# A change to a kernel

A Trainium2 kernel in raw Bass. Each change is traced through the code before it is run; then its result is given, and at the end why.

## The inputs

From the reference program:

~~~python
D_MODEL = 1024
BATCH = 1
SEQ = 256
DEPTH = 1
CHUNK = 64
Q_BLOCK = 128
EPS = 1e-6
FOX_HEADS = 4
FOX_DIM = 128
GDN_HEADS = 4
GDN_DK = 128
GDN_DV = 128
GDN_CONV = 4
SB_HEADS = 4
SB_DIM = 128
MEM_TOKENS = 256
MEM_HEADS = 4
MEM_DIM = 128
D_FF = 2816
FFN_CONV = 3
N_BRANCH = 3
FOX_W = FOX_HEADS * FOX_DIM
GDN_KW = GDN_HEADS * GDN_DK
GDN_VW = GDN_HEADS * GDN_DV
SB_W = SB_HEADS * SB_DIM
MEM_W = MEM_HEADS * MEM_DIM
IN_SPLITS = (
    FOX_W, FOX_W, FOX_W, FOX_HEADS,
    GDN_KW, GDN_KW, GDN_VW, GDN_HEADS, GDN_HEADS, GDN_VW,
    SB_W, SB_W, SB_W,
    N_BRANCH * D_MODEL,
)
N_IN = sum(IN_SPLITS)
RET_WIDTH = D_MODEL // 2
RET_HEADS = 4
RET_HEAD_DIM = RET_WIDTH // RET_HEADS
CONV_WIDTH = D_MODEL - RET_WIDTH
CONV_GROUPS = 8
CONV_K = 3
MIX_WIDTH = RET_WIDTH + CONV_WIDTH
IN_COLS = 4 * RET_WIDTH + 3 * CONV_WIDTH
CHUNK_2 = 128
ROPE_BASE = 10000.0
N_GROUPS = 8
EXPERTS_PER_GROUP = 8
N_EXPERTS = N_GROUPS * EXPERTS_PER_GROUP
TOP_K = 2
MOE_BLOCK = 128
def setup_inputs(seed=0):
    out = dict(first_inputs(seed))
    for name, value in second_inputs(seed + 1).items():
        if name != "x":
            out[name + "_2"] = value
    return out
def setup_inputs(seed=0):
    import zlib
    import numpy as np
    out = dict(_drawn_inputs(seed))
    spreads = {}
    factors = {'fox_qnorm': 5.192,
     'fox_knorm': 7.632,
     'gdn_onorm': 3.56,
     'gate_bias': 8.0,
     'norm_xq': 8.0,
     'norm_mem': 8.0,
     'mq_norm': 8.0,
     'mk_norm': 8.0,
     'ffn_conv_b': 4.565,
     'ret_gn_w_2': 5.577,
     'norm2_w_2': 3.207,
     'router_g_b_2': 8.0,
     'router_e_b_2': 8.0,
     'final_norm_w_2': 2.845}
    for name, (base, spread) in spreads.items():
        noise = np.random.default_rng([zlib.crc32(name.encode()), seed]).standard_normal(out[name].shape)
        drawn = base * np.exp(spread * noise) if base else spread * noise
        out[name] = __import__('jax').numpy.asarray(drawn.astype(out[name].dtype))
    for name, factor in factors.items():
        out[name] = (out[name] * factor).astype(out[name].dtype)
    return out
~~~

## The kernel

This version passes the check below. Parts that the changes do not touch are left out, as marked.

~~~python
from contextlib import ExitStack
import numpy as np
import concourse.bass as bass
from concourse import mybir
ALU = mybir.AluOpType
ACT = mybir.ActivationFunctionType
F32 = mybir.dt.float32
I32 = mybir.dt.int32
BF16 = mybir.dt.bfloat16
F32R = mybir.dt.float32r
AX = mybir.AxisListType.X
P = 128
T = 256
TT = T // P
D = 1024
DC = D // P
# ... lines 17 to 22 left out
GROUP = 4
NG = E // GROUP
MAXPASS = T // CAP
# ... lines 26 to 33 left out
def columns(*parts):
    at, n = {}, 0
    for name, width in parts:
        at[name] = slice(n, n + width)
        n += width
    return at, n
C1, NC1 = columns(("ident", P), ("ones", 256), ("inv1024", P), ("eps", 1), ("before", P), ("slots", CAP),
# ... lines 41 to 45 left out
SM, NSM = columns(("norm_mix", DC), ("norm_xq", DC), ("norm_mem", DC), ("norm_ffn", DC), ("norm1", DC),
                  ("norm2", DC), ("final", DC), ("fox_q", 1), ("fox_k", 1), ("gdn_o", 1), ("mq", 1), ("mk", 1),
                  ("ret_gn", H), ("gate_b", 3 * DC), ("gdn_conv", 48), ("ffn_conv", 6 * FC), ("ffn_b", 2 * FC),
                  ("conv2", 12), ("rows", 3))
UNITS = [f"{_w}{_u}" for _w in ("gq", "gk", "gv", "gz", "fq", "fk", "fv", "sq", "sk", "sv") for _u in range(2)]
for _b in "acb":
    UNITS += [f"g{_b}00", f"g{_b}01", f"o{_b}_0", f"g{_b}10", f"g{_b}11", f"o{_b}_1"]
UNITS += [f"{_w}{_u}" for _w in ("out0", "out1", "mk", "mq", "mv", "mo_") for _u in range(2)]
UNITS += ["U0", "U1"]
for _j in range(FC // 2):
# ... lines 56 to 62 stand in the diff
            if name not in sems:
                sems[name] = ctx.enter_context(nc.semaphore(name))
            return sems[name]
        WORDS = 57000
        arena_at = -(-nc.sbuf_base // 32) * 32
        arena = ctx.enter_context(nc.sbuf_tensor("arena", [P, WORDS], F32))
        psum = ctx.enter_context(nc.psum_tensor("psum", [P, 8, 512], F32))
        warm_out = ctx.enter_context(nc.sbuf_tensor("warm_out", [P, 16], F32))
        n_iter_i = ctx.enter_context(nc.sbuf_tensor("n_iter_i", [P, 1], I32))
        def half(v, w=T):
            return v.rearrange("p (a b) -> p a b", b=w)
        def placed(name, at, shape, dtype=F32):
            assert at + int(np.prod(shape)) <= WORDS, (name, at, shape)
            t = nc.alloc_sbuf_tensor_at(name, [P, *shape], dtype, offset=arena_at + 4 * at)
            return t[(slice(None),) * (1 + len(shape))]
        def rounded(name, at, *shape):
            return placed(name, at, shape, F32R)
        def carve(stage, at, *parts):
            tensors = {}
            for name, *shape in parts:
                tensors[name] = placed(f"{stage}_{name}", at, shape)
                at += int(np.prod(shape))
            return tensors, at
        A, FREE = carve("a", 0, ("gdn_qk", H, 2, T), ("gdn_v", H, T), ("kd", 2 * H, 2, P), ("k_in", 2 * H, P),
                        ("k_tail", 2 * H, P), ("eg", H, T))
        RING = FREE
        raw = carve("w", RING, ("raw", RAW, UNIT))[0]["raw"]
# ... lines 90 to 93 left out
        B, LATE = carve("all", RINGS_END, ("c1", NC1), ("sm", NSM), ("rb", 72), ("x", DC, T), ("h", DC, T), ("h_lo", DC, T),
                        ("sq", DC, T))
        c1, sm, rb, x, h, sq = (B[k] for k in ("c1", "sm", "rb", "x", "h", "sq"))
        H_AT = LATE - 3 * DC * T
        h_high, h_low = rounded("h_high", H_AT, DC, T), rounded("h_low", H_AT + DC * T, DC, T)
        AB, _ = carve("a", LATE, ("t", 2 * H, P), ("u", 2 * H, P), ("fox_q", H, T), ("fox_k", H, T), ("fox_v", TT, 512),
# ... lines 100 to 102 left out
        A["tmp"] = carve("a", _ - DC * ROWS_W, ("tmp", 512))[0]["tmp"]
        A["h"] = carve("a", LATE, ("h", DC, T))[0]["h"]
        A["lm"], A["xx"] = (half(sq[:, 4 * i:4 * i + 4, :].rearrange("p a b -> p (a b)"), P) for i in range(2))
        A["gsb"] = half(sq[:, 4:8, :].rearrange("p a b -> p (a b)"), 512)
        A["tmp2"] = carve("a", LATE, ("tmp2", 4, 512))[0]["tmp2"]
# ... lines 108 to 110 left out
        yb = rounded("yb_high", LATE + 9 * W4, H, T), rounded("yb_low", LATE + 8 * W4, H, T)
        A["mixed"] = carve("a", 0, ("mixed", DC, T))[0]["mixed"]
        mixed = rounded("mixed_high", 3 * W4, DC, T), rounded("mixed_low", 5 * W4, DC, T)
        M, _ = carve("m", LATE, ("mem", DC, T), ("hm_hi", DC, T), ("hm_lo", DC, T), ("q", H, T), ("k", H, T), ("v", TT, 512),
# ... lines 115 to 117 left out
        F, _ = carve("f", LATE + DC * T, ("y", 3, 2, T), ("sa", 3, T), ("act", 2, T), ("act_hi", 4, T), ("act_lo", 4, T),
# ... lines 119 to 122 left out
        R, _ = carve("r", LATE, ("cat", DC, T), ("q", H, T), ("k", H, T), ("kraw", H, T), ("v", TT, 512), ("qraw", H, T),
                     ("g", H, T), ("gb", H, T), ("gc", H, T), ("pt", 2, 384))
        R["c2"] = carve("r", 0, ("c2", NC2))[0]["c2"]
        cat = rounded("cat_high", LATE + 2 * W4, DC, T), rounded("cat_low", LATE + 4 * W4, DC, T)
        R_G = LATE + DC * T + 6 * W4
        R_END = -(-_ // 8) * 8
        r_gained = rounded("r_gained_high", R_G, DC, T), rounded("r_gained_low", R_END, DC, T)
        X, X_END = carve("x", LATE, ("lg", TT, 72), ("one_g", TT, 8), ("el", TT, E), ("r", TT, 64),
                     ("gate", TT, E), ("member", TT, E), ("rank", TT, E), ("htok", TT, D), ("s", TT, GROUP * CAP),
                     ("sg", TT, GROUP * P), ("xt", DC, P), ("sil", P), ("act", P), ("actT", P), ("yb", T),
                     ("scat", T), ("count", 80))
# ... lines 134 to 139 stand in the diff
            return c1[base:base + rows, s.start + lo:s.start + lo + n]
        def S_(name, i=0, base=0, rows=P):
            c = SM[name].start + i
            return sm[base:base + rows, c:c + 1]
        ident = C("ident")
        class Banks:
            def __init__(self, name, banks):
                self.banks, self.name, self.units = banks, name, {}
            def fill(self, pe, unit):
# ... lines 149 to 153 left out
                return psum[:, self.banks[b], :]
# ... lines 155 to 159 left out
            def wait(self, eng, unit):
                n = self.units[unit]
                eng.wait_ge(*self.full(unit))
                return psum[:, self.banks[n % len(self.banks)], :]
# ... lines 164 to 170 left out
        E_W, E_END = carve("e", 0, *((f"{nm}{b}", *shape) for b in range(2)
                                 for nm, shape in (("gu", (DC, 2, 512)), ("dn", (4, D)))))
        assert E_END == RINGS_END
        E_W["gu2"] = carve("e", X_END, ("gu2", DC, 2, 512))[0]["gu2"]
        E_W["dn2"] = carve("e", H_AT + DC * T, ("dn2", 4, D))[0]["dn2"]
        E_W["gu3_lo"] = carve("e", RINGS_END + C1_EARLY, ("gu3_lo", DC // 2, 2, 512))[0]["gu3_lo"]
        E_W["gu3_hi"] = carve("e", H_AT - DC * T, ("gu3_hi", DC // 2, 2, 512))[0]["gu3_hi"]
        E_W["dn3"] = carve("e", X_END + 2 * SLOT, ("dn3", 4, D))[0]["dn3"]
        expert_dn = [E_W[f"dn{j}"] for j in range(GROUP)]
# ... lines 180 to 196 left out
        NORMS = ("mix", "mem", "xq", "ffn", "n1", "n2", "final")
        def quarter(name, q):
            return 4 * NORMS.index(name) + q + 1
# ... lines 200 to 209 left out
        def _(pe):
# ... lines 211 to 218 left out
            def chunk_of(pair, *at):
                return [v[(slice(None), *at)] for v in pair]
            HI = (h_high, h_low)
            def split_input(name):
                return "input_low", lambda k: quarter(name, k // 2)
# ... lines 224 to 260 left out
            def mean_square(name, first=0, last=DC):
                ps = aux.fill(pe, f"ms_{name}") if first == 0 else psum[:, 4 + aux.units[f"ms_{name}"] % 4, :]
                for k in range(first, last):
                    pe.wait_ge(sem("squares"), quarter(name, k // 2))
# ... lines 265 to 343 left out
            def pv(name, hd, ready, pt, v):
                ps = aux.fill(pe, f"{name}{hd}")
                pe.wait_ge(sem(ready), hd + 1)
                mm(ps[:, 0:T], v[:, 0, hd * P:(hd + 1) * P], pt[:, hd % 2, 0:T], start=True, stop=False,
                   skip_group_check=True)
                aux.filled(mm(ps[:, P:T], v[:, 1, hd * P:(hd + 1) * P], pt[:, hd % 2, T:384], start=False, stop=True,
                              skip_group_check=True), f"{name}{hd}")
# ... lines 351 to 360 left out
            def sb_sums(hd):
# ... lines 362 to 367 left out
                mm(ps[:, T:384], C("tri"), lk[:, T:384], start=False, stop=True,
                   skip_group_check=True).then_inc(sem("sb_sum"), 1)
# ... lines 370 to 530 left out
            def up(c):
# ... lines 532 to 535 left out
                for g in range(2):
                    for k in range(DC):
                        chunk_ready(ready, k, seen)
                        last = product(ps[:, g, :], chunk_of(w, k, slice(g * P, (g + 1) * P)),
                                       chunk_of(f_gained if c < 2 else HI, k, slice(None)), k == 0, k == DC - 1)
# ... lines 541 to 547 left out
            def down(j):
                w = parts(f"D{j}", 2)
                ends = j == FC // 2 - 1
                steps = [(c, n) for c in range(2) for n in range(DC)]
                for c, n in sorted(steps, key=lambda step: step[1] // 2) if ends else steps:
                    if n == 0:
                        pe.wait_ge(sem("ffn_act"), 2 * j + c + 1)
                    last = product(down_ps[n // 2][:, n % 2, :], chunk_of(w, c, slice(n * P, (n + 1) * P)),
                                   chunk_of((act_high, act_low), (2 * j + c) % 4, slice(None)),
                                   j == 0 and c == 0 and n % 2 == 0, ends and c == 1, skip_group_check=True)
# ... lines 558 to 561 left out
                done[f"D{j}"] = aux.full("down3") if ends else (sem("ffn_act_used"), 2 * j + 2)
# ... lines 563 to 580 left out
            pe.wait_ge(sem("input_low"), quarter("n1", 3))
# ... lines 582 to 615 left out
            for t in range(TT):
                aux.filled(mm(router_ps[t], C("ones", 1, 0, P), rb[0:1, :], start=False, stop=True), f"router{t}")
            for t in range(TT):
                for hf in range(2):
                    ps = proj.fill(pe, f"htok{t}{hf}")
                    for i in range(4):
                        last = nc.tensor.transpose(ps[:, i * P:(i + 1) * P], h[:, 4 * hf + i, t * P:(t + 1) * P], ident)
# ... lines 623 to 630 stand in the diff
            ps = aux.fill(pe, "rank")
            mm(ps[:, 0:E], C("before"), X["member"][:, 0, :], start=True, stop=True)
            mm(ps[:, E:2 * E], C("ones", n=P), X["member"][:, 0, :], start=True, stop=False)
            mm(ps[:, E:2 * E], C("before"), X["member"][:, 1, :], start=False, stop=True)
            mm(ps[:, 2 * E:3 * E], C("ones", n=P), X["member"][:, 0, :], start=True, stop=False)
            aux.filled(mm(ps[:, 2 * E:3 * E], C("ones", n=P), X["member"][:, 1, :], start=False, stop=True), "rank")
            keep_x(2, 3)
            pe.wait_ge(sem("zeroed"), 1)
            pe.wait_ge(sem("ranked"), 1)
            pe.wait_ge(sem("n_iter"), 1)
            n_iter = pe.value_load(n_iter_i[0:1, 0:1], min_val=NG, max_val=NG * MAXPASS)
            def gate_up(i, j):
                pe.wait_ge(sem(f"gu_loaded{j}"), gu_landed(j, i))
                for k in range(DC):
                    for s in range(4):
                        last = mm(half(psum[32 * s:32 * s + 32, GU_BANK[j % 2], 0:256], P),
                                  X["xt"][:, k, CAP * j:CAP * (j + 1)],
                                  expert_gu(j, k)[:, :, s * P:(s + 1) * P], start=(k == 0), stop=(k == DC - 1))
                last.then_inc(sem("gate_up"), 1)
            with pe.Fori(0, n_iter) as i:
                pe.wait_ge(sem("placed"), i + 1)
                for c in range(DC):
                    for t in range(TT):
                        last = mm(psum[:, 4 + c // 4, (c % 4) * P:(c % 4 + 1) * P], X["htok"][:, t, c * P:(c + 1) * P],
# ... lines 655 to 660 left out
                gate_up(i, 0)
                gate_up(i, 1)
                for j in range(GROUP):
                    q = i * GROUP + (j + 1)
                    if j >= 2:
                        gate_up(i, j)
                    if j == 0:
                        pe.wait_ge(sem("places"), i + 1)
                    for t in range(TT):
                        last = nc.tensor.transpose(psum[:, 7, 256 + t * P:256 + (t + 1) * P],
                                                   X["sg"][:, t, j * P:(j + 1) * P], ident)
                    last.then_inc(sem("scatter"), 1)
                    pe.wait_ge(sem("e_act"), q)
                    nc.tensor.transpose(psum[:, GU_BANK[j % 2], 256:384], X["act"], ident).then_inc(sem("e_turned"), 1)
                    pe.wait_ge(sem("e_actT"), q)
                    pe.wait_ge(sem("scatter_kept"), q)
                    pe.wait_ge(sem(f"dn_loaded{j}"), (i + 1) * 16)
                    for c in range(4):
                        for s in range(4):
                            last = mm(psum[32 * s:32 * s + 32, 7, 0:256], X["actT"][:, CAP * c:CAP * (c + 1)],
# ... lines 681 to 699 stand in the diff
            ac = nc.scalar.activation
            def link(ins):
                chain[0] += 1
                ins.then_inc(sem("act_chain"), 1)
                act.wait_ge(sem("act_chain"), chain[0])
            warmed = [0]
            def warm(function):
                n = warmed[0]
                ac(warm_out[0:1, n:n + 1], c1[0:1, C1["eps"]], function)
                warmed[0] += 1
            def root(unit, out, n=T):
                ps = aux.wait(act, unit)[:, 0:n]
                ps = ps if n == T else half(ps)
                link(ac(out, ps, ACT.Sqrt, bias=C("eps")))
                aux.release(act, unit)
                act.sem_inc(sem("root_ready"), 1)
            def squares(name, src, ready):
                for q in range(DC // 2):
                    act.wait_ge(*ready(q))
                    ac(sq[:, 2 * q:2 * q + 2, :], src[:, 2 * q:2 * q + 2, :], ACT.Square).then_inc(sem("squares"), 1)
# ... lines 720 to 723 left out
            def gained_high(name, src, ready, gain, dst):
                for k in range(DC):
                    if k % 2 == 0:
                        act.wait_ge(*ready(k // 2))
                    ac(dst[:, k, :], src[:, k, :], ACT.Copy, scale=S_(gain, k)).then_inc(sem("gained_high"), 1)
# ... lines 729 to 738 left out
            squares("mix", x, lambda q: (sem("x_loaded"), 16))
            ahead(UNITS[0], 0)
            warm(ACT.Sqrt)
# ... lines 742 to 745 left out
            cv = lambda ch, tap: S_("gdn_conv", 4 * ch + tap)
            def conv_dst(ch):
                return A["gdn_qk"][:, ch % H, ch // H, :] if ch < 2 * H else A["gdn_v"][:, ch % H, :]
            for nm, first in (("gq", 0), ("gk", H), ("gv", 2 * H)):
                for u in range(2):
                    ps = half(proj.wait(act, f"{nm}{u}"))
                    for i in range(2):
                        ch = first + 2 * u + i
                        last = ac(conv_dst(ch), ps[:, i, :], ACT.Copy, scale=cv(ch, 3))
# ... lines 755 to 758 left out
            ac(rw[0:H, 4, :], ps[0:H, 0:T], ACT.Abs, bias=S_("rows", 0, 0, H))
            ac(rw[64:64 + H, 4, :], ps[64:64 + H, 0:T], ACT.Abs, bias=S_("rows", 2, 64, H))
            link(ac(rw[32:32 + H, 2, :], ps[32:32 + H, 0:T], ACT.Sigmoid))
            ac(rw[0:H, 4, :], rw[0:H, 4, :], ACT.Exp, scale=-1.0)
            ac(A["st"][64:64 + H, 30:31], S_("rows", 1, 64, H), ACT.Exp)
            link(ac(rw[64:64 + H, 4, :], rw[64:64 + H, 4, :], ACT.Exp, scale=-1.0))
            ac(rw[0:H, 5, :], rw[0:H, 4, :], ACT.Ln, bias=1.0)
            ac(rw[64:64 + H, 5, :], rw[64:64 + H, 4, :], ACT.Ln, bias=1.0).then_inc(sem("rows_ln"), 1)
# ... lines 767 to 772 left out
            for hd in range(H):
# ... lines 774 to 776 left out
                ac(sq[:, 2 * hd:2 * hd + 2, :], A["gdn_qk"][:, hd, :, :], ACT.Square).then_inc(sem("gdn_sq"), 1)
# ... lines 778 to 807 left out
            for hd in range(H):
                ac(sq[:, hd, :], A["fox_q"][:, hd, :], ACT.Square).then_inc(sem("fox_sq_q"), 1)
            for hd in range(H):
                ac(sq[:, H + hd, :], A["fox_k"][:, hd, :], ACT.Square).then_inc(sem("fox_sq_k"), 1)
# ... lines 812 to 832 left out
            for t in range(TT):
                ps = aux.wait(act, f"turn_k{t}")
                for hd in range(H):
                    un = t * H + hd
                    ac(A["k_in"][:, un, :], ps[:, hd * P:(hd + 1) * P], ACT.Copy, scale=A["tok"][:, t, 16 + hd:17 + hd])
                    last = ac(A["k_tail"][:, un, :], ps[:, hd * P:(hd + 1) * P], ACT.Copy,
                              scale=A["tok"][:, t, 4 + hd:5 + hd])
                aux.emptied(last, f"turn_k{t}")
                ps = aux.wait(act, f"turn_v{t}")
                for hd in range(H):
                    un = t * H + hd
                    last = ac(A["v_in"][:, un, :], ps[:, hd * P:(hd + 1) * P], ACT.Copy,
                              scale=A["tok"][:, t, 8 + hd:9 + hd])
# ... lines 846 to 848 left out
            def solve_evac(lv, t):
                ps = aux.wait(act, f"x{lv}{t}")
                for hd in range(H):
                    un = t * H + hd
                    last = ac(A["xx"][:, un, :], ps[:, hd * P:(hd + 1) * P], ACT.Copy,
                              scale=A["tok"][:, t, 8 + hd:9 + hd])
# ... lines 855 to 857 left out
            def softmax_exp(buf, st, pre, hd, spans):
                act.wait_ge(sem(f"{pre}_max"), hd + 1)
                for t, (lo, n) in enumerate(spans):
                    last = ac(buf[:, hd % 2, lo:lo + n], buf[:, hd % 2, lo:lo + n], ACT.Exp,
                              bias=st[:, 8 * (hd % 2) + 2 + t:8 * (hd % 2) + 3 + t],
                              accum_out=st[:, 8 * (hd % 2) + 4 + t:8 * (hd % 2) + 5 + t])
# ... lines 864 to 895 left out
            def sb_log(hd):
# ... lines 897 to 904 left out
                ac(w, w, ACT.Ln, bias=1.0).then_inc(sem("sb_ln"), 1)
# ... lines 906 to 909 left out
            def gates(b, hf, p):
                if hf and not p:
                    ahead(f"o{b}_0")
                ps = half(proj.wait(act, f"g{b}{hf}{p}"))
# ... lines 914 to 916 left out
                for i in range(2):
                    br = "abc".index(b)
                    last = ac(A["gsb"][:, n % 2, i * T:(i + 1) * T], ps[:, i, :], ACT.Sigmoid,
                              bias=S_("gate_b", br * DC + hf * 4 + 2 * p + i))
# ... lines 921 to 934 left out
            for hd in range(H):
                ac(sq[:, hd, :], A["gdn_v"][:, hd, :], ACT.Square).then_inc(sem("gdn_osq"), 1)
# ... lines 937 to 945 left out
            squares("mem", M["mem"], lambda q: (sem("mem_loaded"), 16))
# ... lines 947 to 986 left out
            def mem_exp(hd):
# ... lines 988 to 990 left out
                for t in range(TT):
                    last = ac(M["s"][:, hd % 2, t * T:(t + 1) * T], ps[:, t, :], ACT.Exp, bias=st[:, 2 + t:3 + t],
                              accum_out=st[:, 4 + t:5 + t])
# ... lines 994 to 1015 left out
            def tap(c):
# ... lines 1017 to 1025 left out
                for g in range(2):
                    ch = g * FC + c
                    last = ac(F["y"][:, c % 3, g, :], ps[:, g, :], ACT.Identity, bias=S_("ffn_b", ch),
                              scale=S_("ffn_conv", 3 * ch + 2))
# ... lines 1030 to 1051 left out
            warm(ACT.Sqrt)
# ... lines 1053 to 1084 left out
            for hd in range(H):
# ... lines 1086 to 1088 left out
                ac(sq[:, hd, :], R["qraw"][:, hd, :], ACT.Square).then_inc(sem("ret_d2"), 1)
            ahead("u21")
            for u in range(2):
                act.wait_ge(sem("conv_in"), u + 1)
                for i in range(2):
                    ch = 2 * u + i
                    last = ac(R["cat"][:, H + ch, :], R["gc"][:, ch, :], ACT.Copy, scale=S_("conv2", 3 * ch + 2))
# ... lines 1096 to 1112 left out
            squares("n2", x, added(3))
            warm(ACT.Sqrt)
            root("ms_n2", sq[:, 0, :])
            for t in range(TT):
                for hf in range(2):
                    ps = proj.wait(act, f"htok{t}{hf}")
                    ac(X["htok"][:, t, hf * 512:(hf + 1) * 512], ps, ACT.Copy).then_inc(sem("htok"), 1)
            warm(ACT.Exp)
            act.wait_ge(sem("group_max"), 1)
            for t in range(TT):
                last = ac(X["r"][:, t, 8:16], X["lg"][:, t, 0:8], ACT.Exp, bias=X["r"][:, t, 1:2],
                          accum_out=X["r"][:, t, 2:3])
# ... lines 1125 to 1127 left out
            warm(ACT.Silu)
            act.wait_ge(sem("n_iter"), 1)
            n_iter = act.value_load(n_iter_i[0:1, 0:1], min_val=NG, max_val=NG * MAXPASS)
            with act.Fori(0, n_iter) as i:
                act.wait_ge(sem("xt_lo"), i + 1)
                ac(X["xt"][:, 0:4, :], half(psum[:, 4, :], P), ACT.Copy).then_inc(sem("xt_lo_kept"), 1)
                for j in range(GROUP):
                    q = i * GROUP + (j + 1)
                    act.wait_ge(sem("gate_up"), q)
                    ac(X["sil"], psum[:, GU_BANK[j % 2], 0:P], ACT.Silu).then_inc(sem("e_silu"), 1)
                    act.wait_ge(sem("scatter"), q)
# ... lines 1139 to 1150 stand in the diff
            chain = [0]
            def link(ins):
                chain[0] += 1
                ins.then_inc(sem("dve_chain"), 1)
                dve.wait_ge(sem("dve_chain"), chain[0])
            roots = [0]
            def inverse_root(rs):
                roots[0] += 1
                dve.wait_ge(sem("root_ready"), roots[0])
                link(V.reciprocal(rs, rs))
            def normalise(name, src, dst, gain, parts=None):
                rs = sq[:, 0, :]
                inverse_root(rs)
                def low_part(q):
                    c = slice(2 * q, 2 * q + 2)
                    dve.wait_ge(sem("input_high"), quarter(name, q))
                    V.tensor_tensor(parts[1][:, c, :], dst[:, c, :], parts[0][:, c, :].bitcast(F32),
                                    ALU.subtract).then_inc(sem("input_low"), 1)
                for k in range(DC):
                    last = V.scalar_tensor_tensor(dst[:, k, :], src[:, k, :], S_(gain, k), rs, ALU.mult, ALU.mult)
# ... lines 1171 to 1179 left out
            def gained_low(name, src, gain, parts, k):
                dve.wait_ge(sem("gained_high"), gained(name, k))
                V.scalar_tensor_tensor(parts[1][:, k, :], src[:, k, :], S_(gain, k), parts[0][:, k, :].bitcast(F32),
# ... lines 1183 to 1202 left out
            V.tensor_scalar(A["st"][:, 24:25], S_("fox_q"), SCALE, None, ALU.mult)
# ... lines 1204 to 1206 left out
            for nm, first in (("gq", 0), ("gk", H), ("gv", 2 * H)):
                for u in range(2):
# ... lines 1209 to 1211 left out
                    for s in (1, 2, 3):
                        for i in range(2):
                            ch = first + 2 * u + i
                            o = conv_dst(ch)[:, s:T]
                            ins = V.scalar_tensor_tensor(o, ps[:, i, 0:T - s], S_("gdn_conv", 4 * ch + 3 - s), o,
# ... lines 1217 to 1228 left out
            V.tensor_scalar(rw[0:H, 4, :], ps[0:H, 0:T], S_("rows", 0, 0, H), 0.0, ALU.add, ALU.min)
            link(V.tensor_scalar(rw[64:64 + H, 4, :], ps[64:64 + H, 0:T], S_("rows", 2, 64, H), 0.0, ALU.add, ALU.max))
            V.tensor_tensor(rw[0:H, 4, :], rw[0:H, 4, :], rw[0:H, 5, :], ALU.subtract)
            link(V.tensor_tensor(rw[64:64 + H, 4, :], rw[64:64 + H, 4, :], rw[64:64 + H, 5, :], ALU.add))
            aux.emptied(V.tensor_tensor_scan(rw[0:H, 3, :], C("ones", H), rw[0:H, 4, :], 0.0, ALU.mult, ALU.add), "rows")
            link(V.tensor_scalar(rw[64:64 + H, 4, :], rw[64:64 + H, 4, :], A["st"][64:64 + H, 30:31], -1.0, ALU.mult, ALU.mult))
            dve.sem_inc(sem("fox_c"), 1)
            link(V.tensor_tensor_scan(rw[64:64 + H, 0, :], C("reset", H, base=64), rw[64:64 + H, 4, :], 0.0, ALU.mult, ALU.add))
            g4 = half(rw[64:64 + H, 0, :], CHUNK)
            V.tensor_tensor(half(rw[64:64 + H, 1, :], CHUNK),
                            g4[:, :, CHUNK - 1:CHUNK].broadcast_to([H, T // CHUNK, CHUNK]), g4,
# ... lines 1240 to 1377 left out
            def sb_keep(hd):
# ... lines 1379 to 1382 left out
                V.tensor_tensor(s, s, C("sb_neg"), ALU.mult).then_inc(sem("sb_lk"), 1)
# ... lines 1384 to 1417 left out
            for hd in range(H):
# ... lines 1419 to 1425 left out
                split(yb[0][:, hd, :], yb[1][:, hd, :], o).then_inc(sem("yb"), 1)
# ... lines 1427 to 1635 left out
            for t in range(TT):
                oh = X["one_g"][:, t, :].rearrange("p (a b) -> p a b", b=1).broadcast_to([P, 8, 8])
# ... lines 1638 to 1651 left out
            for t in range(TT):
                oh = X["one_g"][:, t, :].rearrange("p (a b) -> p a b", b=1).broadcast_to([P, 8, 8])
                ee = r[:, t, 56:64].rearrange("p (a b) -> p a b", a=1).broadcast_to([P, 8, 8])
# ... lines 1655 to 1658 left out
            link(V.tensor_scalar(X["count"][:, 8:8 + MAXPASS - 1], C("steps"), X["count"][:, 0:1], float(NG),
# ... lines 1660 to 1662 left out
            V.tensor_copy(n_iter_i[:, :], X["count"][:, 1:2]).then_inc(sem("n_iter"), 1)
# ... lines 1664 to 1666 left out
            def places(g0):
                for t in range(TT):
                    rk = X["rank"][:, t, bass.ds(g0, GROUP)]
                    last = V.tensor_tensor(half(X["s"][:, t, :], CAP),
                                           C("slots").rearrange("p (a b) -> p a b", a=1).broadcast_to([P, GROUP, CAP]),
                                           rk.rearrange("p (a b) -> p a b", b=1).broadcast_to([P, GROUP, CAP]),
                                           ALU.is_equal)
                last.then_inc(sem("placed"), 1)
            def gated(g0):
                for t in range(TT):
                    gt = X["gate"][:, t, bass.ds(g0, GROUP)]
                    s = X["s"][:, t, :].rearrange("p (a r c) -> p a r c", a=GROUP, r=1).broadcast_to([P, GROUP, 4, CAP])
                    last = V.tensor_tensor(X["sg"][:, t, :].rearrange("p (a r c) -> p a r c", a=GROUP, r=4), s,
                                           gt.rearrange("p (a r c) -> p a r c", r=1, c=1).broadcast_to([P, GROUP, 4, CAP]),
                                           ALU.mult)
                    rk = X["rank"][:, t, bass.ds(g0, GROUP)]
# ... lines 1683 to 1698 left out
            for t in range(TT):
                oh = X["one_g"][:, t, :].rearrange("p (a b) -> p a b", b=1).broadcast_to([P, 8, 8])
                ee = r[:, t, 40:48].rearrange("p (a b) -> p a b", a=1).broadcast_to([P, 8, 8])
# ... lines 1702 to 1705 left out
            dve.wait_ge(sem("n_iter"), 1)
            n_iter = dve.value_load(n_iter_i[0:1, 0:1], min_val=NG, max_val=NG * MAXPASS)
            with dve.Fori(0, n_iter) as i:
                dve.wait_ge(sem("xt_hi"), i + 1)
                V.tensor_copy(X["xt"][:, 4:8, :], half(psum[:, 5, :], P)).then_inc(sem("xt_hi_kept"), 1)
                for j in range(GROUP):
                    q = i * GROUP + (j + 1)
                    dve.wait_ge(sem("e_silu"), q)
                    V.tensor_tensor(X["act"], X["sil"], psum[:, GU_BANK[j % 2], P:2 * P], ALU.mult).then_inc(sem("e_act"), 1)
                    dve.wait_ge(sem("down"), q)
                    V.tensor_copy(X["yb"], psum[:, 7, 0:256]).then_inc(sem("e_y"), 1)
                g0 = ((i + 1) % NG) * GROUP
                dve.wait_ge(sem("places"), i + 1)
                places(g0)
# ... lines 1720 to 1729 stand in the diff
            sp.dma_start(c1[:, 0:C1_EARLY], c1_in[:, 0:C1_EARLY]).then_inc(sem("consts_loaded"), 16)
            sp.dma_start(sm, sm_in).then_inc(sem("consts_loaded"), 16)
            for n, name in enumerate(UNITS):
                if n >= RAW:
                    sp.wait_ge(*done[UNITS[n - RAW]])
                if n == 3:
                    sp.dma_start(A["rows_w"], rows_w_in).then_inc(sem("rows_w_loaded"), 16)
                    sp.dma_start(c1[:, C1_EARLY:], c1_in[:, C1_EARLY:]).then_inc(sem("late_consts_loaded"), 16)
                    sp.dma_start(rb[0:1, :], rb_in).then_inc(sem("rb_loaded"), 16)
                if name == "mk0":
                    sp.wait_ge(sem("mixed"), 4)
                    sp.dma_start(M["mem"], mem_in).then_inc(sem("mem_loaded"), 16)
                if name == "U4":
                    sp.wait_ge(*added(0)(3))
                    sp.dma_start(R["c2"], c2_in).then_inc(sem("c2_loaded"), 16)
                    sp.dma_start(X["router_w"], router_w_in).then_inc(sem("router_w_loaded"), 16)
                sp.dma_start(raw[:, place(name), :], dense_in[n]).then_inc(loaded(name)[0], 16)
            def load_part(e, at, n, dst, landed):
                sp.dma_start(dst, experts_in[bass.ds(e, 1), :, at:at + n].rearrange("a p w -> p (a w)")
# ... lines 1749 to 1755 left out
            sp.wait_ge(sem("ret_p"), H)
            load_gate_up(0, 0)
            sp.wait_ge(sem("cat"), 2 * H)
            load_gate_up(2, 2)
            load_gate_up3(3, "gu3_lo")
            sp.wait_ge(*done[UNITS[LAST - RAW + 2]])
            load_down(0, 0)
            sp.wait_ge(*done[UNITS[LAST]])
            load_gate_up(1, 1)
            load_down(1, 1)
            sp.wait_ge(sem("normed"), chunks("n2"))
            load_down(2, 2)
            sp.wait_ge(sem("x_kept"), 4)
            load_down(3, 3)
            load_gate_up3(3, "gu3_hi")
            sp.wait_ge(sem("n_iter"), 1)
            n_iter = sp.value_load(n_iter_i[0:1, 0:1], min_val=NG, max_val=NG * MAXPASS)
            with sp.Fori(1, n_iter) as i:
                for j in range(GROUP):
                    e = sp.snap((i % NG) * GROUP + j)
                    used = i * GROUP + (j - 3)
                    sp.wait_ge(sem("gate_up"), used)
                    if j < 3:
                        load_gate_up(e, j)
                    else:
                        load_gate_up3(e, "gu3_lo")
# ... lines 1782 to 1790 stand in the diff
    c1 = np.zeros((P, NC1), np.float32)
    def put(c, at, name, v):
        c[:, at[name]] = v
    put(c1, C1, "ident", np.eye(P))
    put(c1, C1, "ones", 1.0)
    put(c1, C1, "inv128", 1.0 / P)
    put(c1, C1, "inv1024", 1.0 / D)
# ... lines 1798 to 1806 left out
    same = i[:, None] // CHUNK == i[None, :] // CHUNK
    put(c1, C1, "chunk_mask", np.where(same & (i[None, :] >= i[:, None]), 0.0, NEG))
    lv = []
    for s in LEVELS:
        lv.append((i[:, None] // (2 * s) == i[None, :] // (2 * s)) & (i[:, None] // s % 2 == 0) & (i[None, :] // s % 2 == 1))
# ... lines 1812 to 1819 left out
    put(c1, C1, "eps", EPS)
    c2 = np.zeros((P, NC2), np.float32)
    hf = P // 2
    rot = np.zeros((P, P))
    rot[i[:hf] + hf, i[:hf]] = -1.0
    rot[i[:hf], i[:hf] + hf] = 1.0
    put(c2, C2, "rot", rot)
    inv = (np.float32(10000.0) ** (-np.arange(hf, dtype=np.float32) / np.float32(hf))).astype(np.float32)
    ang = (np.arange(T, dtype=np.float32)[None, :] * inv[:, None]).astype(np.float32)
# ... lines 1829 to 1833 left out
    for hd in range(H):
        lg = np.log1p(-(2.0 ** (-5.0 - hd)))
        rel = (i[None, :] - i[:, None]).astype(np.float64)
# ... lines 1837 to 1841 left out
def kernel(**inputs):
# ... lines 1843 to 1846 left out
    def chunks(v):
        return np.ascontiguousarray(v.reshape(-1, P).T)
    def tile(w):
        return w.reshape(-1, P, w.shape[1]).transpose(1, 0, 2)
# ... lines 1851 to 1854 left out
    for name, key in (("norm_mix", "norm_mix"), ("norm_xq", "norm_xq"), ("norm_mem", "norm_mem"), ("norm_ffn", "norm_ffn"),
                      ("norm1", "norm1_w_2"), ("norm2", "norm2_w_2"), ("final", "final_norm_w_2"), ("fox_q", "fox_qnorm"),
                      ("fox_k", "fox_knorm"), ("gdn_o", "gdn_onorm"), ("mq", "mq_norm"), ("mk", "mk_norm"),
                      ("ret_gn", "ret_gn_w_2"), ("gate_b", "gate_bias"), ("ffn_b", "ffn_conv_b")):
        put(name, chunks(a[key].reshape(-1)))
    for name, key in (("gdn_conv", "gdn_conv"), ("ffn_conv", "ffn_conv"), ("conv2", "conv_w_2")):
        w = a[key][0]
        put(name, w.reshape(w.shape[0], -1, P).transpose(2, 1, 0).reshape(P, -1))
# ... lines 1863 to 1877 left out
    def lay(name, w):
        dense[ORDER[name]] = tile(w).reshape(P, UNIT)
# ... lines 1880 to 1884 left out
    for bn, b in enumerate("abc"):
        for hf in range(2):
            lay_all(f"g{b}{hf}", col["gate"][:, bn * D + hf * 512:bn * D + (hf + 1) * 512], 256)
        lay_all(f"o{b}_", a[f"w_o{b}"][0], 512)
    for hf in range(2):
        lay_all(f"out{hf}", a["w_out"][0][:, hf * 512:(hf + 1) * 512], 256)
        lay_all(f"o2{hf}", wo2[:, hf * 512:(hf + 1) * 512], 256)
# ... lines 1892 to 1895 left out
    up, dn = a["w_up"][0], a["w_down"][0]
    for c in range(FC):
        lay(f"U{c}", np.concatenate([up[:, c * P:(c + 1) * P], up[:, (FC + c) * P:(FC + c + 1) * P]], 1))
    for j in range(FC // 2):
        lay(f"D{j}", dn[j * 256:(j + 1) * 256])
    for j, name in enumerate(("q2", "k2", "v2", "g2", "gb2", "gc2", "u2")):
        lay_all(name, win2[:, j * 512:(j + 1) * 512], 256)
# ... lines 1903 to 1908 stand in the diff
    ev[:, :, 0] = gub[:, :, 0:4].reshape(E, P, SLOT)
    ev[:, :, 1] = gub[:, :, 4:8].reshape(E, P, SLOT)
    ev[:, :, 2] = a["w_down_2"][0].reshape(E, 4, P, D).transpose(0, 2, 1, 3).reshape(E, P, SLOT)
    del gub
    def features(v):
        return np.ascontiguousarray(v[0].T.reshape(DC, P, T).transpose(1, 0, 2))
    nc = bacc.Bacc("TRN2", target_bir_lowering=False, num_devices=1, dynamic_dma_scratch_size=1024)
# ... lines 1916 to 1926 stand in the diff
~~~

## The check

Each version is built for the chip and then run in the instruction-level simulator with its race detector on. The run must end, and the outputs must be finite and agree with the reference within bounds. A version can fail by a data race, a semaphore race, a deadlock, NaN or inf, wrong values, a read of memory that it has not written, or a refusal by the build. The simulator fills memory that was never written with NaN and refuses most reads of bytes that still belong to an earlier tile.

## Change 1, to the kernel above

~~~diff
--- before.py
+++ after.py
@@ -56,7 +56,7 @@
     UNITS += [f"U{_c}" for _c in (2 * _j + 2, 2 * _j + 3) if _c < FC] + [f"D{_j}"]
 UNITS += [f"{_w}{_u}" for _w in ("q2", "k2", "v2", "gc2", "u2", "gb2", "g2", "o20", "o21") for _u in range(2)]
 ORDER = {name: n for n, name in enumerate(UNITS)}
-def program(nc, c1_in, c2_in, sm_in, rb_in, x_in, mem_in, dense_in, rows_w_in, router_w_in, experts_in, out):
+def program(nc, c1_in, c2_in, sm_in, rb_in, x_in, mem_in, dense_in, rows_w_in, router_w_in, final_w_in, experts_in, out):
     with ExitStack() as ctx:
         sems = {}
         def sem(name):
@@ -134,6 +134,10 @@
         X["zero"] = placed("x_zero", X_END, (P,), BF16)
         X_END += P // 2
         X["router_w"] = carve("x", X_END + 2 * SLOT, ("router_w", DC, 72))[0]["router_w"]
+        tok_w = carve("y", 0, ("w", D))[0]["w"]
+        tok_sq = carve("y", H_AT + 2 * DC * T, ("sq", 2, 512))[0]["sq"]
+        tok_out = carve("y", H_AT, ("out", TT, D))[0]["out"]
+        tok_st = X["r"].rearrange("p a b -> p (a b)")
         def C(name, rows=P, lo=0, n=None, base=0):
             s = C1[name]
             n = s.stop - s.start if n is None else n
@@ -623,8 +627,12 @@
                     proj.filled(last, f"htok{t}{hf}")
             def keep_x(*banks):
                 for b in banks:
-                    mm(psum[:, b, :], ident, x[:, 2 * b:2 * b + 2, :].rearrange("p a b -> p (a b)"), start=True, stop=False,
-                       skip_group_check=True).then_inc(sem("x_kept"), 1)
+                    t = b // 2
+                    for i in range(4):
+                        k = 4 * (b % 2) + i
+                        last = mm(psum[:, b, i * P:(i + 1) * P], x[:, k, t * P:(t + 1) * P], ident, start=(i == 0), stop=False,
+                                  skip_group_check=True)
+                    last.then_inc(sem("x_kept"), 1)
             pe.wait_ge(sem("htok"), 4)
             keep_x(0, 1)
             pe.wait_ge(sem("member"), 1)
@@ -681,19 +689,14 @@
                                       expert_dn[j][:, c, s * T:(s + 1) * T], start=(c == 0), stop=(c == 3))
                     last.then_inc(sem("down"), 1)
                     pe.wait_ge(sem("e_y"), q)
-                    for d in range(2):
-                        for s in range(4):
-                            last = mm(psum[:, s, d * T:(d + 1) * T], X["yb"][32 * s:32 * s + 32, d * P:(d + 1) * P],
-                                      X["scat"][32 * s:32 * s + 32, :], start=False, stop=False, skip_group_check=True)
+                    for t, s in ((0, 0), (0, 2), (1, 1), (1, 3), (0, 1), (0, 3), (1, 0), (1, 2)):
+                        last = mm(psum[:, 2 * t + s // 2, (s % 2) * T:(s % 2 + 1) * T],
+                                  X["scat"][32 * s:32 * s + 32, t * P:(t + 1) * P], X["yb"][32 * s:32 * s + 32, :],
+                                  start=False, stop=False, skip_group_check=True)
             for b in range(4):
                 last = mm(psum[:, b, 0:2], X["zero"][:, 0:P], X["zero"][:, 0:2], start=False, stop=True,
                           skip_group_check=True)
             last.then_inc(sem("moe_done"), 1)
-            ps = psum[:, 4, :]
-            for k in range(DC):
-                pe.wait_ge(sem("squares"), quarter("final", k // 2))
-                last = mm(ps[:, 0:T], C("inv1024"), sq[:, k, :], start=(k == 0), stop=(k == DC - 1))
-            last.then_inc(sem("ms_final"), 1)
         @block.scalar
         def _(act):
             chain = [0]
@@ -1139,12 +1142,11 @@
                     ac(X["scat"], psum[:, 7, 256:512], ACT.Copy).then_inc(sem("scatter_kept"), 1)
                     act.wait_ge(sem("e_turned"), q)
                     ac(X["actT"], psum[:, GU_BANK[j % 2], 256:384], ACT.Copy).then_inc(sem("e_actT"), 1)
+            warm(ACT.Sqrt)
             act.wait_ge(sem("moe_done"), 1)
-            for q in range(DC // 2):
-                ac(sq[:, 2 * q:2 * q + 2, :], half(psum[:, q, :]), ACT.Square).then_inc(sem("squares"), 1)
-            warm(ACT.Sqrt)
-            act.wait_ge(sem("ms_final"), 1)
-            ac(sq[:, 0, :], psum[:, 4, 0:T], ACT.Sqrt, bias=C("eps")).then_inc(sem("root_ready"), 1)
+            for t in range(TT):
+                link(ac(tok_sq, psum[:, 2 * t:2 * t + 2, :], ACT.Square, accum_out=tok_st[:, t:t + 1]))
+                ac(tok_st[:, 4 + t:5 + t], tok_st[:, t:t + 1], ACT.Sqrt, scale=1.0 / D, bias=C("eps")).then_inc(sem("root_ready"), 1)
         @block.vector
         def _(dve):
             V = nc.vector
@@ -1720,10 +1722,13 @@
                 dve.wait_ge(sem("placed"), i + 2)
                 gated(g0)
             dve.wait_ge(sem("moe_done"), 1)
-            inverse_root(sq[:, 0, :])
-            for k in range(DC):
-                V.scalar_tensor_tensor(h[:, k, :], half(psum[:, k // 2, :])[:, k % 2, :], S_("final", k), sq[:, 0, :], ALU.mult,
-                                       ALU.mult).then_inc(sem("result"), 1)
+            dve.wait_ge(sem("final_w_loaded"), 16)
+            for t in range(TT):
+                inverse_root(tok_st[:, 4 + t:5 + t])
+                for hf in range(2):
+                    c = slice(hf * 512, (hf + 1) * 512)
+                    V.scalar_tensor_tensor(tok_out[:, t, c], psum[:, 2 * t + hf, :], tok_st[:, 4 + t:5 + t], tok_w[:, c],
+                                           ALU.mult, ALU.mult).then_inc(sem("result"), 1)
         @block.sync
         def _(sp):
             sp.dma_start(x, x_in).then_inc(sem("x_loaded"), 16)
@@ -1782,9 +1787,12 @@
                         load_gate_up3(e, "gu3_hi")
                     sp.wait_ge(sem("down"), used)
                     load_down(e, j)
+            sp.wait_ge(sem("gate_up"), n_iter * GROUP + (1 - GROUP))
+            sp.dma_start(tok_w, final_w_in).then_inc(sem("final_w_loaded"), 16)
             for q in range(4):
-                sp.wait_ge(sem("result"), 2 * (q + 1))
-                sp.dma_start(out[:, 2 * q:2 * q + 2, :], h[:, 2 * q:2 * q + 2, :]).then_inc(sem("stored"), 16)
+                sp.wait_ge(sem("result"), q + 1)
+                o = (slice(None), q // 2, slice(q % 2 * 512, (q % 2 + 1) * 512))
+                sp.dma_start(out[o], tok_out[o]).then_inc(sem("stored"), 16)
             sp.wait_ge(sem("stored"), 64)
 def constants():
     i = np.arange(P)
@@ -1903,6 +1911,7 @@
     router_w = np.ascontiguousarray(tile(np.concatenate(
         [a["router_g_w_2"][0], a["router_e_w_2"][0].transpose(1, 0, 2).reshape(D, E)], 1)))
     rb = np.ascontiguousarray(np.concatenate([a["router_g_b_2"][0], a["router_e_b_2"][0].reshape(-1)])[None, :])
+    final_w = np.ascontiguousarray(np.broadcast_to(a["final_norm_w_2"].reshape(1, D), (P, D)).astype(f32))
     experts = np.empty((E, P, 3 * SLOT), f32)
     ev = experts.reshape(E, P, 3, SLOT)
     gub = np.stack([a["w_gate_2"][0], a["w_up_2"][0]], 2).reshape(E, DC, P, 1024).transpose(0, 2, 1, 3)
@@ -1916,11 +1925,11 @@
     arrays, args = {}, []
     for name, v in (("c1", c1), ("c2", c2), ("small", sm), ("router_b", rb), ("x_t", features(a["x"])),
                     ("mem_t", features(a["mem"])), ("dense", dense), ("rows_w", rows_w), ("router_w", router_w),
-                    ("experts", experts)):
+                    ("final_w", final_w), ("experts", experts)):
         arrays[name] = v
         args.append(nc.dram_tensor(name, v.shape, mybir.dt.from_np(v.dtype), kind="ExternalInput").ap())
-    args.append(nc.dram_tensor("out_t", (P, DC, T), F32, kind="ExternalOutput").ap())
+    args.append(nc.dram_tensor("out_t", (P, TT, D), F32, kind="ExternalOutput").ap())
     program(nc, *args)
     r = run_bass_kernel_spmd(nc, [arrays], core_ids=[0])
     got = r.results[0]["out_t"]
-    return np.ascontiguousarray(got.transpose(1, 0, 2).reshape(D, T).T)[None]
+    return np.ascontiguousarray(got.transpose(1, 0, 2).reshape(T, D))[None]
~~~

### Trace

1. The hunks in order.
   - `program` gains `final_w_in`.
   - New views: `tok_w` (words 0 to 1023), `tok_sq` (H_AT+4096, 1024 words), `tok_out` (H_AT, 2048 words), `tok_st` (a flat view of `X["r"]`).
   - `keep_x` fills banks 0 to 3 with four 128-wide matmuls each, giving token-major x.
   - The scatter swaps operands and gets a new (t, s) order. The `ms_final` block on PE goes.
   - ACT: `warm` moves up; per t there is a Square with `accum_out`, then a Sqrt with `root_ready`.
   - DVE: a wait on `final_w_loaded`, two `inverse_root` calls, four results.
   - SP: the `tok_w` load and new store slices.
   - Host: `final_w`, the output shape and the final reshape.

2. `keep_x`, values. A matmul gives lhsT.T @ rhs. With lhsT = `x[:, k, t*P:(t+1)*P]` and rhs = `ident`, the output is tokens on partitions and features of chunk k along the columns. Bank 0: t=0, k=0..3. Bank 1: t=0, k=4..7. Bank 2: t=1, k=0..3. Bank 3: t=1, k=4..7. The last trip, b=3, i=3, writes columns 384:512 from k=7. So bank 2t+hf, column i*128 holds feature 512*hf+128*i.

3. Does `start=(i == 0)` lose data? The Trainium skill's PSUM page says a first_mm matmul clears the written bits of the whole bank over the quadrants written. i=0 clears 512 columns and writes 0:128. i=1..3 meet clear bits, overwrite and set them. No later start=True hits the bank, so all 512 columns stand with bits set on all quadrants before the scatter.

4. Does each trip of `keep_x` now read more of x than its wait covers? `keep_x(0, 1)` now reads all eight chunks. They were final before the n2 norm, whose `h` fed the transposes behind `pe.wait_ge(sem("htok"), 4)`. The overwriter of x is `gu3_hi` at H_AT-2048, spanning 4096 words, so x and h. SP issues it after `sp.wait_ge(sem("x_kept"), 4)`. Each bank still increments once, on its last matmul, so 4 means all four banks are done.

5. Scatter indices. `down` puts slots by features s*256..s*256+255 on partitions 32s..32s+31 of bank 7, copied to `yb`. `scat` holds, on the same rows, slot by token. The new product `scat[32s.., t*P:..].T @ yb[32s.., :]` is 128 tokens by 256 features starting at 256*s. The destination is bank 2t+s//2, column (s%2)*256. For s=3, t=1 that is bank 3, columns 256:512, feature 768; by step 2, bank 3 column 256 is feature 512+256. They agree. The eight pairs cover each (t, s) once.

6. Row tiles. The PSUM page warns that different row tiles may not write one bank at the same time. Formerly bank s belonged to row tile s; now bank 0 takes s=0 and s=1. The order is: (bank, row) 0/0, 1/2, 2/1, 3/3, 0/1, 1/3, 2/0, 3/2. Can matmul 5 (0/1) overlap matmul 1 (0/0)? Matmul 5 needs row tile 1, held by matmul 3. The tensor engine page says matmuls start and end in program order, so matmul 3 ends no sooner than matmul 1. Matmul 6 (1/3) needs row tile 3 from matmul 4, which ends after matmul 2. Matmuls 7 (2/0) and 8 (3/2) start no earlier than matmul 6, thus after matmul 4, hence after matmuls 3 and 4 on their banks. The order separates every pair.

7. What about the edges of that group? The next j puts waits on `scatter_kept`, `e_act` and `e_y` in between. The closing `X["zero"]` matmuls use all 128 rows, so they need every row tile free. They add zero.

8. Reuse of `scat` and `yb`. ACT rewrites `scat` after `act.wait_ge(sem("scatter"), q)`, whose transposes are issued after the previous scatter matmuls. `yb` is rewritten after `down` q, also behind them. PE completes matmuls in order, so swapping the operands changes neither edge.

9. `tok_w` overlays words 0:1024 of `gu0`. SP waits for `n_iter * GROUP + (1 - GROUP)`. With n_iter = 8 that is 29. After seven trips the count is 28, and `gate_up(7, 0)` makes 29. That is the last reader of `gu0`, and PE had waited for its load. With n_iter = 16 the threshold is 61, equally the first of the last trip. No later load of `gu0` exists. DVE reads after `dve.wait_ge(sem("final_w_loaded"), 16)`, a full count for one DMA.

10. `tok_sq` lies on `sq`, and so on the second half of `dn2` (H_AT+2048, 4096 words). `tok_out` lies on `h`, the second half of `gu3_hi`. Both are written after `moe_done`, which comes from the last PE matmul, after every expert read and awaited load. The two views are disjoint. `X["r"]` is routing scratch; the printed loop lines do not read it, and lines 1683 to 1698 are left out.

11. ACT end. `link(ac(tok_sq, ..., accum_out=tok_st[:, t:t+1]))` waits for its own completion before Sqrt reads the sum. Sqrt(sum/1024 + eps) goes to column 4+t. `C("eps")` is a [P, 1] bias among the first names of c1, and the old Sqrt used it at this point too. No `link` is issued inside the ACT loop, so the Python count still matches `act_chain`.

12. ACT against DVE on PSUM banks. ACT t=0 reads banks 0 and 1, t=1 banks 2 and 3. DVE starts t=0 after `root_ready` of t=0, posted after Square 0 completed; it reads banks 0 and 1 while ACT may read 2 and 3. DVE t=1 waits for the second `root_ready`. Different banks throughout.

13. DVE and stores. `inverse_root` raises `roots` twice, matching two increments, and its `link` orders the reciprocal before the scalar read. Each `scalar_tensor_tensor` has one PSUM tensor, one SBUF tensor and a [P, 1] scalar: legal. `result` goes 1..4 as t0h0, t0h1, t1h0, t1h1; SP's q=0..3 stores the same halves. `stored` reaches 64.

14. Removed code: `ms_final` and the final `squares` lose producer and waiter together. Host: `final_w` is (128, 1024) and placed in `program`'s argument order. `f32` is defined in unprinted lines, if at all. The result [P, TT, D], transposed and reshaped, gives token t*128+p.

15. Weighing. No fault was found. The riskiest new access is two row tiles sharing one bank in the scatter; the order `((0, 0), (0, 2), (1, 1), (1, 3), (0, 1), ...)` closes it, with in-order matmul completion. Next is `tok_w` over `gu0`, closed by the wait at 4*n_iter-3. The forecast is a pass.

Verdict before the run: it passes the check (chance of passing: 86 in 100).

### Result

The version failed with a data race.

~~~text
PsumBankConflict: PSUM bank conflict (core 0): PE WRITE(psum) and the earlier PE WRITE(psum) both use PSUM bank 0, partitions 0-31, and nothing orders them: the earlier instruction is PE instruction #5457 and engine PE is only synchronized with PE instructions through #5456. PSUM collision: two Tensor Engine matmuls from different row tiles (stationary operands at SBUF partitions 0 and 32, tiling mode 32x128) write the same PSUM bank quadrant (partitions 0-127 and 0-127) without ordering. The PE array runs different row tiles of one tiling mode concurrently; on trn2 this is NRT error 1004 (PSUM_COLLISION) at 4 or more fp32 columns per matmul and silently wrong sums at 1-2 columns.
Prior Instruction I-6311 :  PE Matmult wait:S[e_y]>=R[PE_tmp_6287] out=[dt.float32@psum_set:[[4096, 128], [1, 256]]] in=[dt.float32@x_yb_154_set:[[256, 32], [1, 256]], dt.float32@x_scat_155_set:[[256, 32], [1, 128]]] start_tensor_calc=False stop_tensor_calc=False tile_size=(32, 128) tile_position=(0, 0) 
Current Instruction I-6315 :  PE Matmult out=[dt.float32@psum_set+256:[[4096, 128], [1, 256]]] in=[dt.float32@x_yb_154_set+8192:[[256, 32], [1, 256]], dt.float32@x_scat_155_set+8192:[[256, 32], [1, 128]]] start_tensor_calc=False stop_tensor_calc=False tile_size=(32, 128) tile_position=(32, 0) 
~~~

## Trying a fix

The message pairs two scatter matmuls of one pass: prior I-6311, instruction #5457, stationary rows at partition 0, bank 0 columns 0:256; current I-6315, rows at partition 32, the same bank at +256. They are `(0, 0)` and `(0, 1)`, first and fifth in the new order. PE is synchronized only through #5456. Step 6 took in-order completion for separation, but queue order does not order different row tiles. The changed destination `2 * t + s // 2` set this off: banks 0 and 2 take s=0 and 1, banks 1 and 3 take s=2 and 3. A repair must return each bank to one row tile: bank s, with t choosing the half. `keep_x`, the squares and the result must follow. Waiting between matmuls would keep the conflict-prone layout and add a semaphore.

~~~diff
--- before.py
+++ after.py
@@ -136,5 +136,5 @@
         X["router_w"] = carve("x", X_END + 2 * SLOT, ("router_w", DC, 72))[0]["router_w"]
         tok_w = carve("y", 0, ("w", D))[0]["w"]
-        tok_sq = carve("y", H_AT + 2 * DC * T, ("sq", 2, 512))[0]["sq"]
+        tok_sq = carve("y", H_AT + 2 * DC * T, ("sq", 4, T))[0]["sq"]
         tok_out = carve("y", H_AT, ("out", TT, D))[0]["out"]
         tok_st = X["r"].rearrange("p a b -> p (a b)")
@@ -628,7 +628,6 @@
             def keep_x(*banks):
                 for b in banks:
-                    t = b // 2
                     for i in range(4):
-                        k = 4 * (b % 2) + i
+                        t, k = i // 2, 2 * b + i % 2
                         last = mm(psum[:, b, i * P:(i + 1) * P], x[:, k, t * P:(t + 1) * P], ident, start=(i == 0), stop=False,
                                   skip_group_check=True)
@@ -690,6 +689,6 @@
                     last.then_inc(sem("down"), 1)
                     pe.wait_ge(sem("e_y"), q)
-                    for t, s in ((0, 0), (0, 2), (1, 1), (1, 3), (0, 1), (0, 3), (1, 0), (1, 2)):
-                        last = mm(psum[:, 2 * t + s // 2, (s % 2) * T:(s % 2 + 1) * T],
+                    for t, s in ((0, 0), (0, 1), (0, 2), (0, 3), (1, 0), (1, 1), (1, 2), (1, 3)):
+                        last = mm(psum[:, s, t * T:(t + 1) * T],
                                   X["scat"][32 * s:32 * s + 32, t * P:(t + 1) * P], X["yb"][32 * s:32 * s + 32, :],
                                   start=False, stop=False, skip_group_check=True)
@@ -1146,5 +1145,6 @@
             act.wait_ge(sem("moe_done"), 1)
             for t in range(TT):
-                link(ac(tok_sq, psum[:, 2 * t:2 * t + 2, :], ACT.Square, accum_out=tok_st[:, t:t + 1]))
+                link(ac(tok_sq, psum[:, 0:4, t * T:(t + 1) * T], ACT.Square, accum_out=tok_st[:, t:t + 1]))
+            for t in range(TT):
                 ac(tok_st[:, 4 + t:5 + t], tok_st[:, t:t + 1], ACT.Sqrt, scale=1.0 / D, bias=C("eps")).then_inc(sem("root_ready"), 1)
         @block.vector
@@ -1726,7 +1726,7 @@
             for t in range(TT):
                 inverse_root(tok_st[:, 4 + t:5 + t])
-                for hf in range(2):
-                    c = slice(hf * 512, (hf + 1) * 512)
-                    V.scalar_tensor_tensor(tok_out[:, t, c], psum[:, 2 * t + hf, :], tok_st[:, 4 + t:5 + t], tok_w[:, c],
+                for s in range(4):
+                    c = slice(s * T, (s + 1) * T)
+                    V.scalar_tensor_tensor(tok_out[:, t, c], psum[:, s, t * T:(t + 1) * T], tok_st[:, 4 + t:5 + t], tok_w[:, c],
                                            ALU.mult, ALU.mult).then_inc(sem("result"), 1)
         @block.sync
@@ -1791,5 +1791,5 @@
             sp.dma_start(tok_w, final_w_in).then_inc(sem("final_w_loaded"), 16)
             for q in range(4):
-                sp.wait_ge(sem("result"), q + 1)
+                sp.wait_ge(sem("result"), 2 * (q + 1))
                 o = (slice(None), q // 2, slice(q % 2 * 512, (q % 2 + 1) * 512))
                 sp.dma_start(out[o], tok_out[o]).then_inc(sem("stored"), 16)
~~~

Bank s now takes scatter writes only from row tile s, as before the change. Both token groups share every bank, so both linked Squares now finish before either Sqrt posts `root_ready`; ACT therefore does not read those banks beside DVE. Eight results match SP thresholds 2, 4, 6 and 8. `tok_sq` stays at 1024 words. The remaining risk is the strided four-bank Square with `accum_out`, or a fault that the early stop hid; a pass is likely. Chance of passing: 88 in 100.

The patched version ran through, but was refused by a rule of the check.

~~~text
negative_wait: it waits on a semaphore against a negative constant, or a register that may be negative, for which a chip waits for ever: leave such a wait out: ['SP_tmp_10120']
~~~

### A second try, on top of the first

The run shows the PSUM conflict gone: the patched version ran through, and a refusal that the first fault had hidden now shows. The message names one register, `SP_tmp_10120`, as a wait threshold that may be negative. Among the SP lines that the change adds, only `sp.wait_ge(sem("gate_up"), n_iter * GROUP + (1 - GROUP))` waits on a register. It is four times the loaded `n_iter`, less three. Step 9 shows positive values, but the rule goes by what the register may hold; likely `min_val` does not reach it, while the accepted `used` starts from a loop index of 1. The repair needs a constant threshold that still follows the last read of `gu0`. `moe_done` at 1 follows every PE read there, and its closing matmul comes after all trips.

~~~diff
--- before.py
+++ after.py
@@ -1788,5 +1788,5 @@
                     sp.wait_ge(sem("down"), used)
                     load_down(e, j)
-            sp.wait_ge(sem("gate_up"), n_iter * GROUP + (1 - GROUP))
+            sp.wait_ge(sem("moe_done"), 1)
             sp.dma_start(tok_w, final_w_in).then_inc(sem("final_w_loaded"), 16)
             for q in range(4):
~~~

The threshold is the constant 1, so no register derived from `n_iter` remains in a wait after the SP loop. PE increments `moe_done` without waiting for `final_w_loaded`, so no cycle arises; ACT and DVE already wait for the same count. DVE still waits for the full 16 before it reads `tok_w`. The load now starts later, which costs overlap but not order. What remains is another hidden rule or a value error, neither visible in the printed code. Chance of passing: 92 in 100.

The patched version passed the check.

The first patched run no longer met the conflict, and the last run accepted the constant wait; the patched version was not run on a chip. "A repair must return each bank to one row tile" is too strict: a wait on the earlier write's completion would also order the two, untried. "The repair needs a constant threshold" is too narrow: `used` is a register threshold and was accepted. With `min_val=NG` the refused sum was never below 1, so the last patch satisfies the check's rule and mends no fault that a chip would meet. It also over-orders: `tok_w` waits for `moe_done`, giving up the load's overlap with the last trip. A second `sp.Fori(0, n_iter)` waiting for `i * GROUP + 1` could keep it, untried.

## Why change 1 failed

The Trainium skill's PSUM page says that different row tiles cannot access one bank at the same time, has a kernel guard PSUM by bank and quadrant rather than by address, and leaves the ordering to software. Before the change, `psum[:, s, d * T:(d + 1) * T]` gave each bank one row tile.

The second refusal has its own rule: a wait threshold held in a register must not be possibly negative. With `min_val=NG` the sum was positive in fact; the rule judged the register.

This pair was not run on a chip. The page measures error 1004 for row tiles that collide in a bank, but whether three intervening matmuls keep entries 1 and 5 apart is not settled.

The trace in hindsight. Step 6 met the exact pair and closed it: "Matmul 5 needs row tile 1, held by matmul 3... The order separates every pair." It assumed that a matmul starts only when the previous one in its row tile has ended. The tensor engine page states only the order, and also says that one matmul's drain overlaps the next one's fill. No printed `wait_ge` stands between the eight matmuls. Banks 1, 2 and 3 were shared in the same way (entries 2 and 6, 3 and 7, 4 and 8), and step 15 repeats the false closure.

Step 9 worked out the value of `n_iter * GROUP + (1 - GROUP)` but did not ask whether the check could take that register for negative. Its n_iter = 8 cannot occur if `E` is the printed `N_EXPERTS` of 64: `NG` is then 16 and `min_val=NG`. Its figure 61 for 16 trips stands. The patched version no longer uses that sum.

To carry over. When a change moves outputs of row-tiled matmuls between PSUM banks, list the row tiles of one tiling mode that write each bank quadrant, and require one row tile there (one per bank is the simple form), a wait on the earlier write's completion or an explicit drain. Spacing them with other matmuls, or relying on in-order completion, does not satisfy the checker. For a wait on a register, ask also whether the check can take the register for negative.
